# Two-layer transformer: stick-breaking and differential attention, dense then routed-expert feed-forward

A Trainium2 kernel in raw Bass, and a series of changes to it. Each change is traced through the code, then its result is given.

The kernel runs one instruction stream per engine, and explicit semaphores order them. The sync engine loads weight pieces into the seven slots of `raw`; the scalar engine rounds each piece into one of three `w_hi` slots, the vector engine puts the remainder into `w_lo`, and the PE multiplies both and raises `piece_used`. Two layers of attention come first, the dense feed-forward in layer 0, and then a run of expert blocks of 128 rows each, with block 0 and the last block written out and the rest in a loop. An expert block takes 42 pieces over `E_CH` = 7 chunks of hidden columns: gate and up products, a product in `hid`, a transpose through PSUM bank 7 into `he_hi` and `he_lo`, and the down product in banks 4 and 5. Rows for the next block are gathered into banks 1 and 3 and copied to `xe_hi` and `xe_lo`.

## The inputs

The reference program's inputs, by name, type and shape:

~~~text
x: float32 [1, 256, 1024]
w_in: float32 [2, 1024, 3072]
w_out: float32 [2, 1024, 1024]
attn_norm: float32 [2, 1024]
ffn_norm: float32 [2, 1024]
sb_out_norm: float32 [2, 64]
diff_subln: float32 [2, 128]
lambda_q1: float32 [2, 64]
lambda_k1: float32 [2, 64]
lambda_q2: float32 [2, 64]
lambda_k2: float32 [2, 64]
rel_bias: float32 [32, 4]
dense_w_gate: float32 [1, 1024, 2816]
dense_w_up: float32 [1, 1024, 2816]
dense_w_down: float32 [1, 2816, 1024]
router_w: float32 [1, 1024, 8]
expert_w_gate: float32 [1, 8, 1024, 3584]
expert_w_up: float32 [1, 8, 1024, 3584]
expert_w_down: float32 [1, 8, 3584, 1024]
final_norm: float32 [1024]
~~~

## The kernel

This version passes the check below. Parts that the changes do not touch are left out, as marked.

~~~python
from contextlib import ExitStack
import math
import numpy as np
import concourse.bass as bass
from concourse import mybir
F32 = mybir.dt.float32
F32R = mybir.dt.float32r
BF16 = mybir.dt.bfloat16
I32 = mybir.dt.int32
ALU = mybir.AluOpType
ACT = mybir.ActivationFunctionType
AX = mybir.AxisListType
P = 128
D = 1024
S = 256
TT = S // P
KT = D // P
DEPTH = 2
SB_HEADS, DF_HEADS, HD = 8, 4, 64
HALF = SB_HEADS * HD
QKV = 6 * HALF
FD = 2816
FE = 3584
NE = 8
EPS = 1e-6
CH = 512
N_BUCKETS, MAX_DISTANCE = 32, 128
MASKED = -1.0e30
PIECE = 2048
RAW = 7
SPL = 3
D_FULL = FD // CH
D_REST = FD - D_FULL * CH
FT = FD // P
E_CH = FE // CH
PROJ = 12
WOUT = 4
DENSE_GU = 4 * D_FULL + 2
DENSE_DN = FD * D // (P * PIECE)
LAYER1 = PROJ + WOUT + DENSE_GU + DENSE_DN
MOE0 = LAYER1 + PROJ + WOUT
PER_BLOCK = 6 * E_CH
MAX_BLOCKS = S * 2 // P + NE - 1
TAB = MAX_BLOCKS + 1
NOT_CHOSEN = 1000.0
PAIRS = SB_HEADS // 2
ZW = 3 * P
STEPS = DF_HEADS * TT
SIGN = -2 ** 31
C_ID, C_NTRI, C_NONE, C_TRIS, C_ONE, C_IOTA = (P * i for i in range(6))
C_REV = 6 * P
C_E = C_REV + NE
C_LE = C_E + NE
C_B = C_LE + NE * NE
C_OH = C_B + TAB
C_MASKED = C_OH + 384
C_FLIP = C_MASKED + DF_HEADS
C_END = C_FLIP + P
CONSTS = C_OH
# ... lines 60 to 85 left out
def lambda_init(layer):
    return 0.8 - 0.6 * math.exp(-0.3 * layer)
def build(nc, x, w_in, w_out, attn_norm, ffn_norm, sb_out_norm, diff_subln, lambda_q1, lambda_k1,
          lambda_q2, lambda_k2, rel_bias, dense_w_gate, dense_w_up, dense_w_down, router_w,
          expert_w_gate, expert_w_up, expert_w_down, final_norm, consts, out):
    with ExitStack() as ctx:
        def sb(name, shape, dt=F32, stack=ctx):
            return stack.enter_context(nc.sbuf_tensor(name, shape, dt))
        def sem(name):
            return ctx.enter_context(nc.semaphore(name))
# ... lines 96 to 111 left out
        ps = ctx.enter_context(nc.psum_tensor("ps", [P, 8, 512], F32))
# ... lines 113 to 116 left out
            def sp_(name, shape, dt=F32):
                return sb(name, shape, dt, phase)
# ... lines 119 to 149 left out
        with ExitStack() as phase:
            def se(name, shape, dt=F32):
                return sb(name, shape, dt, phase)
            xe_hi = se("xe_hi", [P, KT, P], F32R)
            xe_lo = se("xe_lo", [P, KT, P], F32R)
            rows3 = se("rows3", [P, 3, TT, D], BF16)
            onehot = se("onehot", [P, TT, P], BF16)
            hot32 = se("hot32", [P, TT, P])
            onehotT = se("onehotT", [P, TT, P], F32R)
            he_hi = se("he_hi", [P, 2, 4, P], F32R)
            he_lo = se("he_lo", [P, 2, 4, P], F32R)
            ye_hi = se("ye_hi", [P, D], F32R)
            ye_lo = se("ye_lo", [P, D], F32R)
            sil = se("sil", [P, 2, CH])
            hid = se("hid", [P, 2, CH])
            rT = se("rT", [P, KT, S])
            rw = se("rw", [P, KT, NE])
            lgT = se("lgT", [NE, S])
            lg = se("lg", [P, TT, NE])
            lg2 = se("lg2", [P, TT, NE])
# ... lines 170 to 196 left out
        scratch = nc.dram_tensor("bias_scratch", (DF_HEADS, 384), F32, kind="Internal").ap()
        ident = cst[:, C_ID:C_ID + P]
        neg_tri = cst[:, C_NTRI:C_NTRI + P]
        neg_one = cst[:, C_NONE:C_NONE + P]
        iota = cst[:, C_IOTA:C_IOTA + P]
        raw_in = [sem(f"raw_in{i}") for i in range(RAW)]
        hi_ready, lo_ready, piece_used = sem("hi_ready"), sem("lo_ready"), sem("piece_used")
        x_in = [sem("x_in0"), sem("x_in1")]
        cst_in, small_in, lam_ld, bkt_in = (sem(n) for n in ("cst_in", "small_in", "lam_ld", "bkt_in"))
        ident_in = sem("ident_in")
        rw_in = sem("rw_in")
        gain_first, gain_in = sem("gain_first"), sem("gain_in")
        x_done, tile0_done = [sem("x_done0"), sem("x_done1")], sem("tile0_done")
        eps_done, row_rstd_done = sem("eps_done"), sem("row_rstd_done")
        row_ss_done = sem("row_ss_done")
        ss_done, head_sums, head_rstd_done, sb_rows = (sem(n) for n in ("ss_done", "head_sums", "head_rstd_done", "sb_rows"))
        rows_done = [sem("rows_done0"), sem("rows_done1")]
        t_done, t_hi, t_lo = sem("t_done"), sem("t_hi"), sem("t_lo")
        proj_saved, proj_saved2 = sem("proj_saved"), sem("proj_saved2")
# ... lines 216 to 246 left out
        def halves(view, col):
            return [view[:, 4 * h:4 * h + 4, col:col + CH] for h in range(2)]
# ... lines 249 to 260 left out
        def expert_pieces():
            order = []
            for c in range(E_CH + 1):
                if c < E_CH:
                    order += [("gate", c, 0), ("gate", c, 1), ("up", c, 0), ("up", c, 1)]
                if c > 0:
                    order += [("down", c - 1, 0), ("down", c - 1, 1)]
            return order
        ORDER = expert_pieces()
        assert len(ORDER) == PER_BLOCK and PER_BLOCK % RAW == 0 and PER_BLOCK % SPL == 0
        AT = {k: i for i, k in enumerate(ORDER)}
        ROUNDS = PER_BLOCK // RAW
        def landed(n, b=None):
            return 16 * (n // RAW + 1) if b is None else b * (16 * ROUNDS) + 16 * (n // RAW + 1)
        def nth(n, b=None):
            return n if b is None else b * PER_BLOCK + n
        def split_hi(act, n, b=None):
            act.wait_ge(raw_in[n % RAW], landed(n, b))
            if n >= SPL:
                act.wait_ge(piece_used, nth(n - SPL + 1, b))
            nc.scalar.activation(w_hi[:, n % SPL, :], raw[:, n % RAW, :], ACT.Copy).then_inc(hi_ready, 1)
        def split_lo(dve, n, b=None):
            dve.wait_ge(hi_ready, nth(n + 1, b))
            nc.vector.tensor_tensor(w_lo[:, n % SPL, :], raw[:, n % RAW, :],
                                    w_hi[:, n % SPL, :].bitcast(F32), ALU.subtract).then_inc(lo_ready, 1)
        block = ctx.enter_context(nc.Block())
        @block.sync
        def _(sp):
            for t in range(TT):
                sp.dma_start(xs[:, t, :], x[0, t * P:t * P + P, :]).then_inc(x_in[t], 16)
            def load(n, src, b=None):
                if n >= RAW:
                    sp.wait_ge(lo_ready, nth(n - RAW + 1, b))
                dst = raw[:, n % RAW, :].rearrange("p (k n) -> p k n", n=src.shape[-1])
                sp.dma_start(dst, src).then_inc(raw_in[n % RAW], 16)
            def small_loads():
                sp.dma_start(bkt[:, 0:384], consts[0:N_BUCKETS + 1, C_OH:C_OH + 384]).then_inc(bkt_in, 16)
                sp.dma_start(bkt[0:N_BUCKETS, 384:384 + DF_HEADS], rel_bias[:, :]).then_inc(bkt_in, 16)
                sp.dma_start(bkt[N_BUCKETS:N_BUCKETS + 1, 384:384 + DF_HEADS],
                             consts[N_BUCKETS:N_BUCKETS + 1, C_MASKED:C_FLIP]).then_inc(bkt_in, 16)
                sp.dma_start(flip[:], consts[:, C_FLIP:C_END]).then_inc(bkt_in, 16)
                for i, v in enumerate((lambda_q1, lambda_q2, lambda_k1, lambda_k2)):
                    sp.dma_start(lam_in[:, i], v.rearrange("l d -> (l d)").partition_broadcast(P)).then_inc(lam_ld, 16)
                sp.dma_start(g_sb[:].rearrange("p l d -> p (l d)"),
                             sb_out_norm.rearrange("l d -> (l d)").partition_broadcast(P)).then_inc(small_in, 16)
                sp.dma_start(g_df[:].rearrange("p l d -> p (l d)"),
                             diff_subln.rearrange("l d -> (l d)").partition_broadcast(P)).then_inc(small_in, 16)
            for n, src in enumerate(sources):
                load(n, src)
                if n == 0:
                    sp.dma_start(cst[:, P:CONSTS], consts[:, P:CONSTS]).then_inc(cst_in, 16)
                if n == 1:
                    small_loads()
            def load_block(b, e):
                for i, (kind, c, h) in enumerate(ORDER):
                    if kind == "down":
                        src = edown_v[e, :, 4 * c + 2 * h:4 * c + 2 * h + 2, :]
                    else:
                        src = (egate_v if kind == "gate" else eup_v)[e, :, 4 * h:4 * h + 4, c * CH:c * CH + CH]
                    load(MOE0 + i, src.rearrange("e p k n -> (e p) k n"), b)
            load_block(0, slice(0, 1))
            sp.wait_ge(tab_done, 1)
            final = sp.value_load(nbi[0:1, 0:1], min_val=3, max_val=MAX_BLOCKS - 1)
            with sp.Fori(1, final + 1) as b:
                load_block(b, bass.ds(sp.value_load(ebi[0:1, bass.ds(b, 1)], min_val=0, max_val=NE - 1), 1))
            for t in range(TT):
                sp.wait_ge(out_rows, t + 1)
                sp.dma_start(out[0, t * P:t * P + P, :], hn[:, t, :]).then_inc(out_sent, 16)
            sp.wait_ge(out_sent, 16 * TT)
        @block.gpsimd
        def _(pool):
            norms = [attn_norm[0], ffn_norm[0], attn_norm[1], ffn_norm[1], final_norm]
            def load_gain(m):
                pool.wait_ge(rows_done[1], [None, 1, 3, 4, 6][m])
                pool.dma_start(gain[:], norms[m].partition_broadcast(P)).then_inc(gain_in, 16)
            pool.wait_ge(vrow_done, 1)
            pool.dma_start(scratch, vrow[:]).then_inc(scratch_done, 16)
            pool.wait_ge(scratch_done, 16)
            pool.dma_start(bias_up, bass.AP(scratch.tensor, 0, [[1, P], [384, DF_HEADS], [1, S]])).then_inc(bias_in, 16)
            def causal(tile, parity):
                for h in range(2):
                    v = tile[:, parity, h].rearrange("p (a q) -> p a q", q=P)[:, 0:3:2, :]
                    last = nc.gpsimd.affine_select(out=v, in_=v, compare_op=ALU.is_gt, fill=0.0, base=0,
                                                   pattern=[[0, 2], [1, P]], channel_multiplier=-1)
                return last
            for l in range(DEPTH):
                for g in range(PAIRS):
                    i = PAIRS * l + g
                    pool.wait_ge(sp_done, i + 1)
                    causal(spl, g % 2).then_inc(spm_done, 1)
                    pool.wait_ge(a_done, i + 1)
                    causal(att, g % 2).then_inc(am_done, 1)
                    if g == 0 and l == 0:
                        load_gain(1)
                pool.wait_ge(sbo_saved, l + 1)
                pool.wait_ge(small_in, 16 * 2)
                for t in range(TT):
                    h = hn[:, t, 0:HALF].rearrange("p (h d) -> p h d", d=HD)
                    nc.gpsimd.tensor_tensor(h, h, g_sb[:, l, :].unsqueeze(1).to_broadcast([P, SB_HEADS, HD]),
                                            ALU.mult).then_inc(sb_rows, 1)
                if l == 0:
                    load_gain(2)
                    load_gain(3)
            pool.wait_ge(piece_used, MOE0)
            pool.dma_start(rw[:], router_w[0].rearrange("(k p) e -> p k e", p=P)).then_inc(rw_in, 16)
            for t in range(TT):
                pool.wait_ge(rows_done[t], 6)
                nc.gpsimd.tensor_copy(rows3[:, 0, t], hn[:, t]).then_inc(part_done, 1)
            pool.wait_ge(part_done, TT + 1)
            nc.gpsimd.tensor_tensor(rows3[:, 2], hn[:], rows3[:, 1], ALU.subtract).then_inc(rest_done, 1)
            load_gain(4)
        @block.tensor
        def _(pe):
            def mm3(o, s_hi, s_lo, m_hi, m_lo, start, stop):
                pe.matmul(o, s_hi, m_hi, start=start, stop=False, skip_group_check=True)
                pe.matmul(o, s_hi, m_lo, start=False, stop=False, skip_group_check=True)
                return pe.matmul(o, s_lo, m_hi, start=False, stop=stop, skip_group_check=True)
            def piece(n, b=None):
                pe.wait_ge(lo_ready, nth(n + 1, b))
                return w_hi[:, n % SPL, :], w_lo[:, n % SPL, :]
            def columns_out(n, bank, half, k_tiles=4, width=CH):
                hi, lo = piece(n)
                for ct in range(width // P):
                    o = ps[:, bank + ct // 2, (ct % 2) * S:(ct % 2) * S + S]
                    for k in range(k_tiles):
                        kk = k_tiles * half + k
                        c0 = k * width + ct * P
                        last = mm3(o, hi[:, c0:c0 + P], lo[:, c0:c0 + P], aT_hi[:, kk, :], aT_lo[:, kk, :],
                                   start=(kk == 0 and ct % 2 == 0), stop=(kk == KT - 1))
                last.then_inc(piece_used, 1)
            def rows_out(n, bank, half, ends=False):
                hi, lo = piece(n)
                for t in range(TT):
                    for k in range(4):
                        kk = 4 * half + k
                        last = mm3(ps[:, bank + t, :], aT_hi[:, kk, t * P:t * P + P], aT_lo[:, kk, t * P:t * P + P],
                                   hi[:, k * CH:k * CH + CH], lo[:, k * CH:k * CH + CH],
                                   start=(kk == 0), stop=(kk == KT - 1))
                    if ends and t == 0:
                        last.then_inc(tile0_done, 1)
                last.then_inc(piece_used, 1)
            def turn_rows(r, banks=range(4)):
                for t in range(TT):
                    if len(banks) == 4:
                        pe.wait_ge(rows_done[t], r + 1)
                    for j in banks:
                        for q in range(2):
                            last = pe.transpose(ps[:, 4 + j, (2 * q + t) * P:(2 * q + t) * P + P],
                                                hn[:, t, (2 * j + q) * P:(2 * j + q) * P + P], ident)
                        if t == TT - 1:
                            last.then_inc(t_done, 1)
            pe.wait_ge(ident_in, 16)
            for l in range(DEPTH):
                n0 = LAYER1 * l
                turn_rows(3 * l)
                if l == 0:
                    pe.wait_ge(cst_in, 16)
                def project(u, bank):
                    for half in range(2):
                        if u == 0:
                            pe.wait_ge(t_lo, 12 * l + 2 + 2 * half)
                        (rows_out if u in (2, 5) else columns_out)(n0 + 2 * u + half, bank, half)
                def z_pair(g):
                    for m in range(2):
                        q = qk_sb[HD * m:HD * m + HD, g, :]
                        k = qk_sb[HD * m:HD * m + HD, 4 + g, :]
# ... lines 427 to 450 left out
                if l == 0:
                    pe.wait_ge(bkt_in, 64)
                    pe.matmul(ps[0:DF_HEADS, 7, 0:384], bkt[:, 384:384 + DF_HEADS], bkt[:, 0:384],
                              start=True, stop=True).then_inc(vrow_mm, 1)
# ... lines 455 to 494 left out
                def turn_weights(j):
                    pe.wait_ge(w_done, STEPS * l + j + 1)
                    if j >= 2:
                        pe.wait_ge(wt_saved, STEPS * l + j - 1)
                    for kb in range(j % 2 + 1):
                        last = pe.transpose(ps[:, 2 + j % 2, kb * P:kb * P + P], wd[:, j % 2, kb * P:kb * P + P], ident)
                    last.then_inc(wt_done, 1)
# ... lines 502 to 587 left out
            def gather(count):
                pe.wait_ge(hot_ready, count)
                for j in range(2):
                    for q in range(4):
                        k = 4 * j + q
                        for t in range(TT):
                            for part in range(3):
                                last = pe.matmul(ps[:, 1 + 2 * j, q * P:q * P + P], rows3[:, part, t, k * P:k * P + P],
                                                 onehot[:, t, :], start=(t == 0 and part == 0), stop=(t == 1 and part == 2),
                                                 skip_group_check=True)
                    last.then_inc(ga_done, 1)
            def scatter(t, bank=6):
                for c in range(2):
                    for part in (ye_hi, ye_lo):
                        last = pe.matmul(ps[:, bank + c, :], onehotT[:, t, :], part[:, c * CH:c * CH + CH],
                                         start=(part is ye_hi), stop=(part is ye_lo), skip_group_check=True)
                last.then_inc(sc_done[t], 1)
            def expert_block(b, first, last_block=False):
                def expert_in(kind, c, half):
                    n = MOE0 + AT[(kind, c, half)]
                    hi, lo = piece(n, b)
                    if kind == "gate" and c == 0:
                        pe.wait_ge(ga_lo, b * 2 + half + 1)
                    bank = (0 if kind == "gate" else 2) + c % 2
                    for k in range(4):
                        kk = 4 * half + k
                        last = mm3(ps[:, bank, :], xe_hi[:, kk, :], xe_lo[:, kk, :], hi[:, k * CH:k * CH + CH],
                                   lo[:, k * CH:k * CH + CH], start=(kk == 0), stop=(kk == KT - 1))
                    last.then_inc(piece_used, 1)
                def turn_hidden(c):
                    pe.wait_ge(ehid_done, b * E_CH + c + 1)
                    for f in range(4):
                        last = pe.transpose(ps[:, 7, f * P:f * P + P], hid[:, c % 2, f * P:f * P + P], ident)
                    last.then_inc(et_done, 1)
                def expert_down(c, half):
                    hi, lo = piece(MOE0 + AT[("down", c, half)], b)
                    if half == 0:
                        pe.wait_ge(eh_lo, b * E_CH + c + 1)
                    for f in range(2):
                        ff = 2 * half + f
                        for o in range(2):
                            at = f * D + o * CH
                            last = mm3(ps[:, 4 + o, :], he_hi[:, c % 2, ff, :], he_lo[:, c % 2, ff, :], hi[:, at:at + CH], lo[:, at:at + CH],
                                       start=(c == 0 and ff == 0), stop=(c == E_CH - 1 and ff == 3))
                    last.then_inc(piece_used, 1)
                for c in range(E_CH + 1):
                    if c < E_CH:
                        expert_in("gate", c, 0)
                        expert_in("gate", c, 1)
                    if c == 0 and not first:
                        pe.wait_ge(y_lo, b)
                        pe.wait_ge(hot_saved, b)
                        scatter(0)
                    if c == 1 and not first:
                        pe.wait_ge(sc_added[1], b)
                    if 0 < c < E_CH:
                        turn_hidden(c - 1)
                    if c == 2:
                        for t in range(TT):
                            last = pe.transpose(ps[:, 6, t * P:t * P + P], hot32[:, t, :], ident)
                        last.then_inc(hot_t, 1)
                    if c == E_CH - 1 and not last_block:
                        gather(b + 2)
                    if c < E_CH:
                        expert_in("up", c, 0)
                        expert_in("up", c, 1)
                    if c == 0 and not first:
                        pe.wait_ge(sc_added[0], b)
                        scatter(1)
                    if c > 0:
                        expert_down(c - 1, 0)
                        if c == E_CH - 1:
                            turn_hidden(c)
                        expert_down(c - 1, 1)
            pe.wait_ge(rest_done, 2)
            gather(1)
            expert_block(0, True)
            pe.wait_ge(tab_done, 1)
            final = pe.value_load(nbi[0:1, 0:1], min_val=3, max_val=MAX_BLOCKS - 1)
            with pe.Fori(1, final) as b:
                expert_block(b, False)
            expert_block(final, False, last_block=True)
            blocks = final + 1
            pe.wait_ge(y_lo, blocks)
            pe.wait_ge(hot_saved, blocks)
            scatter(0)
            scatter(1, 0)
        @block.scalar
        def _(act):
            act.dma_start(cst[:, C_ID:C_ID + P], consts[:, C_ID:C_ID + P]).then_inc(ident_in, 16)
            act.dma_start(gain[:], attn_norm[0].partition_broadcast(P)).then_inc(gain_first, 16)
            steps = [0]
            def link(ins):
                steps[0] += 1
                ins.then_inc(act_chain, 1)
                act.wait_ge(act_chain, steps[0])
            def copy(dst, src, scale=1.0):
                return nc.scalar.activation(dst, src, ACT.Copy, scale=scale)
            def both(banks):
                return banks.rearrange("p a s -> p (a s)")
            def inverse_root(dst, ln, sums, size):
                link(nc.scalar.activation(ln, sums, ACT.Ln, scale=1.0 / size, bias=eps[:, 0:1]))
                return nc.scalar.activation(dst, ln, ACT.Exp, scale=-0.5)
# ... lines 691 to 700 left out
            def turned(r, banks=range(4)):
                for j in banks:
                    act.wait_ge(t_done, 4 * r + j + 1)
                    dst, done = (rT, rT_done) if r == 5 else (aT_hi, t_hi)
                    copy(both(dst[:, 2 * j:2 * j + 2, :]), ps[:, 4 + j, :]).then_inc(done, 1)
            nc.scalar.preload_act_table_set("natural_log_exp_and_others")
            for l in range(DEPTH):
# ... lines 708 to 719 left out
                def stay_logs(g):
                    act.wait_ge(absz_done, PAIRS * l + g + 1)
                    a = ab[:, g % 2].rearrange("p h q -> p (h q)")
                    link(nc.scalar.activation(a, a, ACT.Exp))
                    nc.scalar.activation(a, a, ACT.Ln, bias=1.0).then_inc(ln_done, 1)
                def weights(g):
                    act.wait_ge(tri_done, PAIRS * l + g + 1)
                    bank = (4, 2)[g % 2]
                    nc.scalar.activation(att[:, g % 2], ps[:, bank:bank + 2, 0:ZW], ACT.Exp).then_inc(a_done, 1)
                split_hi(act, n0 + 3)
                split_hi(act, n0 + 4)
                copy(both(qk_sb[:, 0:4, :]), both(ps[:, 0:2, :]), HD ** -0.5).then_inc(proj_saved, 1)
                split_hi(act, n0 + 5)
                if l == 0:
# ... lines 734 to 738 left out
                act.wait_ge(piece_used, n0 + 6)
                copy(both(v_sb[:]), both(ps[:, 0:2, :])).then_inc(proj_saved, 1)
                weights(0)
                split_hi(act, n0 + 8)
                stay_logs(1)
                split_hi(act, n0 + 9)
                split_hi(act, n0 + 10)
                copy(both(qk_df[:, 0:4, :]), both(ps[:, 0:2, :]), HD ** -0.5).then_inc(proj_saved, 1)
                weights(1)
                stay_logs(2)
                split_hi(act, n0 + 11)
                split_hi(act, n0 + 12)
                copy(both(qk_df[:, 4:8, :]), both(ps[:, 0:2, :])).then_inc(proj_saved, 1)
                weights(2)
                stay_logs(3)
                split_hi(act, n0 + 13)
                def exponentials(s):
                    act.wait_ge(mx_done, STEPS * l + s + 1)
                    for c in range(2):
                        z = zb[:, s % 4, c, 0:P * (s % 2 + 1)]
                        last = nc.scalar.activation(z, z, ACT.Exp, bias=mx[:, s % 3, c:c + 1], accum_out=es[:, s % 3, c:c + 1])
                    last.then_inc(e_done, 1)
# ... lines 761 to 764 left out
                act.wait_ge(pv_done, PAIRS * (l + 1))
                nc.scalar.activation(sq, both(ps[:, 6:8, :]), ACT.Square).then_inc(ss_done, 1)
                for i in range(2, STEPS + 3):
                    if i == 2:
# ... lines 769 to 772 left out
                    if j >= 0:
                        act.wait_ge(wt_done, STEPS * l + j + 1)
                        copy(wT[:, j % 2, 0:P * (j % 2 + 1)], ps[:, 2 + j % 2, 0:P * (j % 2 + 1)]).then_inc(wt_saved, 1)
                    if 3 <= i < STEPS:
                        exponentials(i)
                    if i == STEPS + 1:
                        turned(3 * l + 1, range(2))
                act.wait_ge(pvd_done, l + 1)
                nc.scalar.activation(sq, both(ps[:, 6:8, :]), ACT.Square).then_inc(ss_done, 1)
                act.wait_ge(head_sums, 2 * l + 2)
                inverse_root(head_rstd[:, 0:8], head_ln[:, 0:8], head_ss[:, 0:8], 2 * HD).then_inc(head_rstd_done, 1)
# ... lines 784 to 790 left out
                if l == 0:
                    for n in range(D_FULL + 1):
# ... lines 793 to 802 left out
                        h = hn[:, n % 2, 0:width]
                        nc.scalar.activation(h, both(ps[:, bank:bank + 2, :])[:, 0:width], ACT.Silu).then_inc(silu_done, 1)
                        if last_chunk:
                            split_hi(act, PROJ + WOUT + DENSE_GU + 2)
                        act.wait_ge(hid_done, n + 1)
                        copy(both(hT_hi[:, 4 * n:4 * n + width // S, :]), h).then_inc(hT_hi_done, 1)
                    for i in range(PROJ + WOUT + DENSE_GU + 3, LAYER1 + 2):
                        split_hi(act, i)
                    nc.scalar.preload_act_table_set("natural_log_exp_and_others")
            act.wait_ge(rest_done, 1)
            copy(rows3[:, 1], hn[:]).then_inc(part_done, 1)
            act.wait_ge(gap_done, 1)
            nc.scalar.activation(ed[:], dm[:], ACT.Exp).then_inc(ge_done, 1)
            nc.scalar.preload_act_table(ACT.Silu)
            def gathered(count):
                for j in range(2):
                    act.wait_ge(ga_done, (count - 1) * 2 + j + 1)
                    copy(both(xe_hi[:, 4 * j:4 * j + 4, :]), ps[:, 1 + 2 * j, :]).then_inc(ga_hi, 1)
            def output_hi(b):
                act.wait_ge(piece_used, nth(MOE0, b))
                copy(ye_hi[:], both(ps[:, 4:6, :])).then_inc(y_hi, 1)
            def expert_block(b, first, last_block=False):
                def hi_of(kind, c, half):
                    if not (first and AT[(kind, c, half)] < SPL):
                        split_hi(act, MOE0 + AT[(kind, c, half)], b)
                def silu(c):
                    act.wait_ge(piece_used, nth(MOE0 + AT[("up", c, 1)] + 1, b))
                    nc.scalar.activation(sil[:, c % 2, :], ps[:, c % 2, :], ACT.Silu).then_inc(esilu_done, 1)
                for c in range(E_CH + 1):
                    if c < E_CH:
                        hi_of("gate", c, 0)
                    if c < 2:
                        hi_of("gate", c, 1)
                    if c > 0:
                        silu(c - 1)
                    elif not first:
                        output_hi(b)
                    if 2 <= c < E_CH:
                        hi_of("gate", c, 1)
                    if c < E_CH:
                        hi_of("up", c, 0)
                        hi_of("up", c, 1)
                    else:
                        hi_of("down", c - 1, 0)
                    if c > 0:
                        act.wait_ge(et_done, b * E_CH + c)
                        copy(both(he_hi[:, (c - 1) % 2]), ps[:, 7, :]).then_inc(eh_hi, 1)
                        if c < E_CH:
                            hi_of("down", c - 1, 0)
                        hi_of("down", c - 1, 1)
                    if c == E_CH and not last_block:
                        gathered(b + 2)
            gathered(1)
            expert_block(0, True)
            act.wait_ge(tab_done, 1)
            final = act.value_load(nbi[0:1, 0:1], min_val=3, max_val=MAX_BLOCKS - 1)
            with act.Fori(1, final) as b:
                expert_block(b, False)
            expert_block(final, False, last_block=True)
            blocks = final + 1
            nc.scalar.preload_act_table_set("natural_log_exp_and_others")
# ... lines 864 to 866 left out
        def _(dve):
            steps = [0]
            def link(ins):
                steps[0] += 1
                ins.then_inc(dve_chain, 1)
                dve.wait_ge(dve_chain, steps[0])
            V = nc.vector
            def both(banks):
                return banks.rearrange("p a s -> p (a s)")
            def mean_square(v, sums, size):
                return V.tensor_scalar(v, sums, 1.0 / size, EPS, ALU.mult, ALU.add)
            def refine(fine, y, v, tmp):
                link(V.scalar_tensor_tensor(out=tmp, in0=y, scalar=-0.5, in1=y, op0=ALU.mult, op1=ALU.mult))
                link(V.tensor_tensor(fine, tmp, v, ALU.mult))
                link(V.scalar_tensor_tensor(out=fine, in0=fine, scalar=1.5, in1=y, op0=ALU.add, op1=ALU.mult))
# ... lines 882 to 892 left out
            def turned(r, banks=range(4)):
                for j in banks:
                    dve.wait_ge(t_hi, 4 * r + j + 1)
                    V.tensor_tensor(both(aT_lo[:, 2 * j:2 * j + 2, :]), ps[:, 4 + j, :],
                                    both(aT_hi[:, 2 * j:2 * j + 2, :]).bitcast(F32), ALU.subtract).then_inc(t_lo, 1)
            V.memset(eps[:], EPS).then_inc(eps_done, 1)
            for l in range(DEPTH):
# ... lines 900 to 907 left out
                def minus_abs(g):
                    dve.wait_ge(z_done, PAIRS * l + g + 1)
                    dve.wait_ge(z0_done, PAIRS * l + g + 1)
                    bank = (4, 2)[g % 2]
                    V.tensor_scalar(ab[:, g % 2].bitcast(I32), ps[:, bank:bank + 2, 0:ZW].bitcast(I32), SIGN, None,
                                    ALU.bitwise_or).then_inc(absz_done, 1)
                def softplus(g):
                    dve.wait_ge(ln_done, PAIRS * l + g + 1)
                    bank = (4, 2)[g % 2]
                    V.scalar_tensor_tensor(out=spl[:, g % 2], in0=ps[:, bank:bank + 2, 0:ZW], scalar=0.0, in1=ab[:, g % 2],
                                           op0=ALU.max, op1=ALU.add).then_inc(sp_done, 1)
                if l == 0:
                    dve.wait_ge(lam_ld, 16 * 4)
                    link(V.tensor_tensor(lam_pr[:], lam_in[:, 0:2], lam_in[:, 2:4], ALU.mult))
                    V.tensor_reduce(lam_s[:], lam_pr[:], AX.X, ALU.add).then_inc(lam_sum, 1)
                split_lo(dve, n0 + 3)
                split_lo(dve, n0 + 4)
                if l == 0:
                    dve.wait_ge(vrow_mm, 1)
                    V.tensor_copy(vrow[:], ps[0:DF_HEADS, 7, 0:384]).then_inc(vrow_done, 1)
                dve.wait_ge(piece_used, n0 + 4)
                V.tensor_copy(both(qk_sb[:, 4:8, :]), both(ps[:, 2:4, :])).then_inc(proj_saved2, 1)
                split_lo(dve, n0 + 5)
                minus_abs(0)
# ... lines 932 to 939 left out
                if l == 0:
                    dve.wait_ge(bias_mm, 1)
                    V.tensor_copy(bias[:].rearrange("p h k -> p (h k)"), both(ps[:, 6:8, :])).then_inc(bias_done, 1)
                minus_abs(1)
                split_lo(dve, n0 + 8)
# ... lines 945 to 972 left out
                def rows(c0, t, n_heads):
                    return hn[:, t, c0:c0 + HALF].rearrange("p (h d) -> p h d", h=n_heads)
                def over_d(a, n_heads):
                    return a.unsqueeze(2).to_broadcast([P, n_heads, HALF // n_heads])
                scores(0)
                dve.wait_ge(piece_used, n0 + 12)
                V.tensor_copy(both(v_df[:]), both(ps[:, 0:2, :])).then_inc(v_df_saved, 1)
                if l == 0:
                    dve.wait_ge(small_in, 16 * 2)
                    for i in range(DEPTH):
                        V.tensor_scalar(g_df[:, i, :], g_df[:, i, :], 1.0 - lambda_init(i), None, ALU.mult)
# ... lines 984 to 1016 left out
                for t in range(TT):
                    V.tensor_tensor(rows(HALF, t, DF_HEADS), rows(HALF, t, DF_HEADS),
                                    g_df[:, l, :].unsqueeze(1).to_broadcast([P, DF_HEADS, 2 * HD]), ALU.mult).then_inc(rows_done[t], 1)
                split_lo(dve, n0 + 15)
                turned(3 * l + 1, range(2, 4))
# ... lines 1022 to 1035 left out
                if l == 0:
# ... lines 1037 to 1039 left out
                    for n in range(D_FULL + 1):
# ... lines 1041 to 1050 left out
                        h = hn[:, n % 2, 0:width]
                        V.tensor_tensor(h, h, both(ps[:, bank:bank + 2, :])[:, 0:width], ALU.mult).then_inc(hid_done, 1)
                        if last_chunk:
                            split_lo(dve, PROJ + WOUT + DENSE_GU + 2)
                        dve.wait_ge(hT_hi_done, n + 1)
                        V.tensor_tensor(both(hT_lo[:, 4 * n:4 * n + width // S, :]), h,
                                        both(hT_hi[:, 4 * n:4 * n + width // S, :]).bitcast(F32),
                                        ALU.subtract).then_inc(hT_lo_done, 1)
                    for i in range(PROJ + WOUT + DENSE_GU + 3, LAYER1 + 1):
                        split_lo(dve, i)
                    for t in range(TT):
                        if t == 0:
                            dve.wait_ge(tile0_done, 2)
                        else:
                            dve.wait_ge(piece_used, LAYER1)
                        V.tensor_tensor(xs[:, t, :], xs[:, t, :], both(ps[:, 2 * t:2 * t + 2, :]), ALU.add).then_inc(x_done[t], 1)
                    for t in range(TT):
                        normalise(2, t)
# ... lines 1069 to 1071 left out
            dve.wait_ge(t_done, 24)
            V.tensor_tensor(hn[:], hn[:], rows3[:, 0], ALU.subtract).then_inc(rest_done, 1)
            def row(a, width=NE):
                return cst[:, a:a + width]
            def over_e(a):
                return a.unsqueeze(2).to_broadcast([P, TT, NE])
# ... lines 1078 to 1090 left out
            V.tensor_tensor(chosen[:], oh1[:], oh2[:], ALU.add).then_inc(chosen_done, 1)
            V.tensor_tensor(dm[:], m2[:], m1[:], ALU.subtract).then_inc(gap_done, 1)
            dve.wait_ge(pos_done, 1)
            link(V.tensor_scalar(posm0[:].rearrange("p t e -> p (t e)"), ps[:, 1, 0:TT * NE], NOT_CHOSEN, None, ALU.add))
# ... lines 1095 to 1097 left out
            def one_hot(places):
                for t in range(TT):
                    last = V.tensor_scalar(onehot[:, t, :], iota, places(t), None, ALU.is_equal)
                last.then_inc(hot_ready, 1)
                for t in range(TT):
                    V.tensor_scalar(hot32[:, t, :], iota, places(t), None, ALU.is_equal)
# ... lines 1104 to 1131 left out
            def block_columns():
                for t in range(TT):
                    for i, (table, res) in enumerate(((posm, sel0), (gg, gate))):
                        link(V.tensor_tensor(tmpb[:, i, t], cm[:], table[:, t, :].unsqueeze(1).to_broadcast([P, TAB, NE]), ALU.mult))
                        link(V.tensor_reduce(res[:, t, :], tmpb[:, i, t], AX.X, ALU.add))
                    link(V.scalar_tensor_tensor(out=sel[:, t, :], in0=local[:], scalar=-float(P), in1=sel0[:, t, :],
                                                op0=ALU.mult, op1=ALU.add))
            def gathered(halves_before):
                for j in range(2):
                    dve.wait_ge(ga_hi, halves_before + j + 1)
                    V.tensor_tensor(both(xe_lo[:, 4 * j:4 * j + 4, :]), ps[:, 1 + 2 * j, :],
                                    both(xe_hi[:, 4 * j:4 * j + 4, :]).bitcast(F32), ALU.subtract).then_inc(ga_lo, 1)
            def output_lo(b):
                dve.wait_ge(y_hi, b)
                V.tensor_tensor(ye_lo[:], both(ps[:, 4:6, :]), ye_hi[:].bitcast(F32), ALU.subtract).then_inc(y_lo, 1)
            def add_back(b, t, bank=6):
                dve.wait_ge(sc_done[t], b)
                return V.scalar_tensor_tensor(out=xs[:, t, :], in0=both(ps[:, bank:bank + 2, :]),
                                              scalar=gate[:, t, bass.ds(b - 1, 1)], in1=xs[:, t, :], op0=ALU.mult, op1=ALU.add)
            def expert_block(b, first, last_block=False):
                def lo_of(kind, c, half):
                    if not (first and AT[(kind, c, half)] < SPL):
                        split_lo(dve, MOE0 + AT[(kind, c, half)], b)
                for c in range(E_CH + 1):
                    if c < E_CH:
                        lo_of("gate", c, 0)
                    if c < 2:
                        lo_of("gate", c, 1)
                    if c > 0:
                        dve.wait_ge(esilu_done, b * E_CH + c)
                        V.tensor_tensor(hid[:, (c - 1) % 2, :], sil[:, (c - 1) % 2, :], ps[:, 2 + (c - 1) % 2, :],
                                        ALU.mult).then_inc(ehid_done, 1)
                    elif not first:
                        output_lo(b)
                    if c == 1 and not first:
                        add_back(b, 1).then_inc(sc_added[1], 1)
                    if 2 <= c < E_CH:
                        lo_of("gate", c, 1)
                    if c < E_CH:
                        lo_of("up", c, 0)
                        if c == 0 and not first:
                            add_back(b, 0).then_inc(sc_added[0], 1)
                        lo_of("up", c, 1)
                    else:
                        lo_of("down", c - 1, 0)
                    if c > 0:
                        dve.wait_ge(eh_hi, b * E_CH + c)
                        V.tensor_tensor(both(he_lo[:, (c - 1) % 2]), ps[:, 7, :], both(he_hi[:, (c - 1) % 2]).bitcast(F32),
                                        ALU.subtract).then_inc(eh_lo, 1)
                    if c == 2:
                        dve.wait_ge(hot_t, b + 1)
                        V.tensor_copy(onehotT[:].rearrange("p t s -> p (t s)"), ps[:, 6, 0:TT * P]).then_inc(hot_saved, 1)
                    if first and c == 1:
                        gates()
                    if first and c == 2:
                        block_list()
                    if first and c == 3:
                        block_columns()
                    if c == 4 and not last_block:
                        one_hot(lambda t: sel[:, t, bass.ds(b + 1, 1)])
                    if 0 < c < E_CH:
                        lo_of("down", c - 1, 0)
                    if c > 0:
                        lo_of("down", c - 1, 1)
                    if c == E_CH and not last_block:
                        gathered(b * 2 + 2)
            gathered(0)
            expert_block(0, True)
            dve.wait_ge(tab_done, 1)
            final = dve.value_load(nbi[0:1, 0:1], min_val=3, max_val=MAX_BLOCKS - 1)
            with dve.Fori(1, final) as b:
                expert_block(b, False)
            expert_block(final, False, last_block=True)
            blocks = final + 1
            output_lo(blocks)
# ... lines 1207 to 1210 left out
_INS = ["x", "w_in", "w_out", "attn_norm", "ffn_norm", "sb_out_norm", "diff_subln", "lambda_q1", "lambda_k1",
        "lambda_q2", "lambda_k2", "rel_bias", "dense_w_gate", "dense_w_up", "dense_w_down", "router_w",
        "expert_w_gate", "expert_w_up", "expert_w_down", "final_norm"]
def kernel(**inputs):
# ... lines 1215 to 1219 left out
    args = [nc.dram_tensor(n, a.shape, mybir.dt.from_np(a.dtype), kind="ExternalInput").ap() for n, a in arrays.items()]
    out = nc.dram_tensor("out_x", (1, S, D), F32, kind="ExternalOutput").ap()
# ... lines 1222 to 1225 left out
~~~

## The check

Each version is built for the chip and then run in the instruction-level simulator with its race detector on. The run must end, and the outputs must be finite and agree with the reference within bounds. A version can fail by a data race (a PSUM bank conflict among them), a semaphore race, a deadlock, NaN or inf, wrong values, a read of memory that it has not written, or a refusal by the build. The simulator fills memory that was never written with NaN and refuses most reads of bytes that still belong to an earlier tile.

## Change 1, to the kernel above

~~~diff
--- before.py
+++ after.py
@@ -674,8 +674,8 @@
             scatter(1, 0)
         @block.scalar
         def _(act):
-            act.dma_start(cst[:, C_ID:C_ID + P], consts[:, C_ID:C_ID + P]).then_inc(ident_in, 16)
             act.dma_start(gain[:], attn_norm[0].partition_broadcast(P)).then_inc(gain_first, 16)
+            act.dma_start(cst[:], consts[:, 0:CONSTS]).then_inc(cst_in, 16)
             steps = [0]
             def link(ins):
                 steps[0] += 1
~~~

The scalar queue's first constants load, which brought only the identity columns and counted on `ident_in`, becomes a load of all of `cst` counted on `cst_in`, issued after the `gain` load. Two things are to be checked: whether `pe.wait_ge(ident_in, 16)` has an increment that satisfies it, and whether the loads counted on `cst_in` are ordered where they write the same columns of `cst`.

The removed load was the one that ended in `.then_inc(ident_in, 16)`; the load in its place raises `cst_in`. `pe.wait_ge(ident_in, 16)` stays ahead of the first `turn_rows`, so the PE loses the increment it waits for. That is a fault of its own: the PE would stop there.

`CONSTS` is 860, and the new scalar load writes columns 0 to 859 of `cst`. The sync stream still issues `sp.dma_start(cst[:, P:CONSTS], consts[:, P:CONSTS]).then_inc(cst_in, 16)`, which writes columns 128 to 859. Before it stand the two `x` loads and `load(0, src)`, which does not wait since 0 is below `RAW`; before the scalar load stands only the `gain` load.

So 732 columns have two writers on two queues with no wait between them, and the Trainium skill's DMA page allows only a completion semaphore to order such transfers. This race is met first, at the start of both streams. The bytes are equal, so on a chip the overlap alone would leave `cst` right, but the PE would still hang.

Verdict: it fails with a data race.

Result: the version failed with a data race.

~~~text
RaceCondition: Single-core race (core 0)
WRITE(cst) without proper synchronization with prior op WRITE(cst) that updates cst_in to 16, but this WRITE only waited on cst_in >= 0. Both are SDMA packets (numbered per (queue, engine) ring, over the whole run, in the order their producers registered them): prior is packets on HWDGE queue of Activation (qActDynamicHW) engines 0,1,2,3,4,5,6,7,8,9,10,11,12,13,14,15 (#1 on engine 0); current is packets on HWDGE queue of SP (qSPDynamicHW) engines 0,1,2,3,4,5,6,7,8,9,10,11,12,13,14,15 (#3 on engine 0): different DMA queues, and nothing but a waited semaphore orders packets across queues. Remedy [cut]
[cut]
~~~

## Change 2, to the kernel above

~~~diff
--- before.py
+++ after.py
@@ -156,8 +156,8 @@
             onehot = se("onehot", [P, TT, P], BF16)
             hot32 = se("hot32", [P, TT, P])
             onehotT = se("onehotT", [P, TT, P], F32R)
-            he_hi = se("he_hi", [P, 2, 4, P], F32R)
-            he_lo = se("he_lo", [P, 2, 4, P], F32R)
+            he_hi = se("he_hi", [P, 4, P], F32R)
+            he_lo = se("he_lo", [P, 4, P], F32R)
             ye_hi = se("ye_hi", [P, D], F32R)
             ye_lo = se("ye_lo", [P, D], F32R)
             sil = se("sil", [P, 2, CH])
@@ -627,7 +627,7 @@
                         ff = 2 * half + f
                         for o in range(2):
                             at = f * D + o * CH
-                            last = mm3(ps[:, 4 + o, :], he_hi[:, c % 2, ff, :], he_lo[:, c % 2, ff, :], hi[:, at:at + CH], lo[:, at:at + CH],
+                            last = mm3(ps[:, 4 + o, :], he_hi[:, ff, :], he_lo[:, ff, :], hi[:, at:at + CH], lo[:, at:at + CH],
                                        start=(c == 0 and ff == 0), stop=(c == E_CH - 1 and ff == 3))
                     last.then_inc(piece_used, 1)
                 for c in range(E_CH + 1):
@@ -640,7 +640,7 @@
                         scatter(0)
                     if c == 1 and not first:
                         pe.wait_ge(sc_added[1], b)
-                    if 0 < c < E_CH:
+                    if c > 0:
                         turn_hidden(c - 1)
                     if c == 2:
                         for t in range(TT):
@@ -656,8 +656,6 @@
                         scatter(1)
                     if c > 0:
                         expert_down(c - 1, 0)
-                        if c == E_CH - 1:
-                            turn_hidden(c)
                         expert_down(c - 1, 1)
             pe.wait_ge(rest_done, 2)
             gather(1)
@@ -844,9 +842,11 @@
                         hi_of("up", c, 1)
                     else:
                         hi_of("down", c - 1, 0)
+                        if not last_block:
+                            gathered(b + 2)
                     if c > 0:
                         act.wait_ge(et_done, b * E_CH + c)
-                        copy(both(he_hi[:, (c - 1) % 2]), ps[:, 7, :]).then_inc(eh_hi, 1)
+                        copy(both(he_hi[:]), ps[:, 7, :]).then_inc(eh_hi, 1)
                         if c < E_CH:
                             hi_of("down", c - 1, 0)
                         hi_of("down", c - 1, 1)
@@ -1174,10 +1174,11 @@
                         lo_of("up", c, 1)
                     else:
                         lo_of("down", c - 1, 0)
+                        if not last_block:
+                            gathered(b * 2 + 2)
                     if c > 0:
                         dve.wait_ge(eh_hi, b * E_CH + c)
-                        V.tensor_tensor(both(he_lo[:, (c - 1) % 2]), ps[:, 7, :], both(he_hi[:, (c - 1) % 2]).bitcast(F32),
-                                        ALU.subtract).then_inc(eh_lo, 1)
+                        V.tensor_tensor(both(he_lo[:]), ps[:, 7, :], both(he_hi[:]).bitcast(F32), ALU.subtract).then_inc(eh_lo, 1)
                     if c == 2:
                         dve.wait_ge(hot_t, b + 1)
                         V.tensor_copy(onehotT[:].rearrange("p t s -> p (t s)"), ps[:, 6, 0:TT * P]).then_inc(hot_saved, 1)
@@ -1193,8 +1194,6 @@
                         lo_of("down", c - 1, 0)
                     if c > 0:
                         lo_of("down", c - 1, 1)
-                    if c == E_CH and not last_block:
-                        gathered(b * 2 + 2)
             gathered(0)
             expert_block(0, True)
             dve.wait_ge(tab_done, 1)
~~~

The change reduces `he_hi` and `he_lo` to one slot, turns every hidden chunk early in the next step, and adds earlier `gathered` calls, dropping the vector engine's later one. Two things are to be checked: whether each `he_hi` write follows the last `expert_down` read of the previous chunk, and whether the scalar engine's `gathered` calls match, in `ga_hi` counts, those of the vector engine.

On the PE, step `c` runs `turn_hidden(c - 1)` behind the previous step's `expert_down` and ahead of its own. The scalar copy into `he_hi` waits for `et_done` from that turn's last transpose. The Trainium skill's TensorE page states that matmuls complete in program order, so each rewrite follows the previous chunk's reads. This place holds.

In step 7 the scalar engine now calls `gathered(b + 2)` twice, before the `he_hi` copy and after `hi_of("down", c - 1, 1)`; the vector engine calls `gathered(b * 2 + 2)` once. In block 0 the first scalar call takes `ga_hi` from 2 to 4, and at 3 the vector engine subtracts from bank 1. The second scalar call waits for `ga_done` 3, long reached, and reads bank 1 again.

Between its calls the scalar engine waits for `et_done` 7, which reaches back to the multiply behind `ehid_done` 7, issued before that subtract, and for an older piece. The two reads of bank 1 are unordered, a collision by the skill's PSUM page. The surplus also meets block 1's `ga_hi` waits early, but that lies a block later.

Verdict: it fails with a data race.

Result: the version failed with a data race.

~~~text
PsumBankConflict: PSUM bank conflict (core 0): Activation READ(ps) and the earlier DVE READ(ps) both use PSUM bank 1, partitions 0-31, and nothing orders them: the earlier instruction is DVE instruction #412 and engine Activation is only synchronized with DVE instructions through #410. Two engines may not access one 2048-byte PSUM bank within the same 32-partition quadrant at the same time, reads included and whether or not their bytes overlap (here partitions 0-127 on DVE and 0-127 on Activation): the bank is one single-ported RAM per partition and the hardware does not arbitrate. On trn2 the NEFF runs to completion and NRT reports TRAINIUM_NC_ERROR_TYPE_PSUM_COLLISION (NRT_EXEC_COMPLETED_WITH_ERR, code 1004), a colliding read can return corrupted data and a colliding Activation or DVE write is mostly dropped; measured for every pairing of a PE write, an Activation read or write and a DVE read or write in one block, clean across quadrants and across banks. Order the two with a semaphore wait, or put them on different banks. (neuron-cc's scheduler fences such pairs, in a pass concourse does not run; Tile serializes the accesses to each PSUM bank.)
[cut]
~~~

## Change 3, to the kernel above

~~~diff
--- before.py
+++ after.py
@@ -156,8 +156,8 @@
             onehot = se("onehot", [P, TT, P], BF16)
             hot32 = se("hot32", [P, TT, P])
             onehotT = se("onehotT", [P, TT, P], F32R)
-            he_hi = se("he_hi", [P, 2, 4, P], F32R)
-            he_lo = se("he_lo", [P, 2, 4, P], F32R)
+            he_hi = se("he_hi", [P, 4, P], F32R)
+            he_lo = se("he_lo", [P, 4, P], F32R)
             ye_hi = se("ye_hi", [P, D], F32R)
             ye_lo = se("ye_lo", [P, D], F32R)
             sil = se("sil", [P, 2, CH])
@@ -627,7 +627,7 @@
                         ff = 2 * half + f
                         for o in range(2):
                             at = f * D + o * CH
-                            last = mm3(ps[:, 4 + o, :], he_hi[:, c % 2, ff, :], he_lo[:, c % 2, ff, :], hi[:, at:at + CH], lo[:, at:at + CH],
+                            last = mm3(ps[:, 4 + o, :], he_hi[:, ff, :], he_lo[:, ff, :], hi[:, at:at + CH], lo[:, at:at + CH],
                                        start=(c == 0 and ff == 0), stop=(c == E_CH - 1 and ff == 3))
                     last.then_inc(piece_used, 1)
                 for c in range(E_CH + 1):
@@ -640,7 +640,7 @@
                         scatter(0)
                     if c == 1 and not first:
                         pe.wait_ge(sc_added[1], b)
-                    if 0 < c < E_CH:
+                    if c > 0:
                         turn_hidden(c - 1)
                     if c == 2:
                         for t in range(TT):
@@ -656,8 +656,6 @@
                         scatter(1)
                     if c > 0:
                         expert_down(c - 1, 0)
-                        if c == E_CH - 1:
-                            turn_hidden(c)
                         expert_down(c - 1, 1)
             pe.wait_ge(rest_done, 2)
             gather(1)
@@ -844,14 +842,14 @@
                         hi_of("up", c, 1)
                     else:
                         hi_of("down", c - 1, 0)
+                        if not last_block:
+                            gathered(b + 2)
                     if c > 0:
                         act.wait_ge(et_done, b * E_CH + c)
-                        copy(both(he_hi[:, (c - 1) % 2]), ps[:, 7, :]).then_inc(eh_hi, 1)
+                        copy(both(he_hi[:]), ps[:, 7, :]).then_inc(eh_hi, 1)
                         if c < E_CH:
                             hi_of("down", c - 1, 0)
                         hi_of("down", c - 1, 1)
-                    if c == E_CH and not last_block:
-                        gathered(b + 2)
             gathered(1)
             expert_block(0, True)
             act.wait_ge(tab_done, 1)
@@ -1174,10 +1172,11 @@
                         lo_of("up", c, 1)
                     else:
                         lo_of("down", c - 1, 0)
+                        if not last_block:
+                            gathered(b * 2 + 2)
                     if c > 0:
                         dve.wait_ge(eh_hi, b * E_CH + c)
-                        V.tensor_tensor(both(he_lo[:, (c - 1) % 2]), ps[:, 7, :], both(he_hi[:, (c - 1) % 2]).bitcast(F32),
-                                        ALU.subtract).then_inc(eh_lo, 1)
+                        V.tensor_tensor(both(he_lo[:]), ps[:, 7, :], both(he_hi[:]).bitcast(F32), ALU.subtract).then_inc(eh_lo, 1)
                     if c == 2:
                         dve.wait_ge(hot_t, b + 1)
                         V.tensor_copy(onehotT[:].rearrange("p t s -> p (t s)"), ps[:, 6, 0:TT * P]).then_inc(hot_saved, 1)
@@ -1193,8 +1192,6 @@
                         lo_of("down", c - 1, 0)
                     if c > 0:
                         lo_of("down", c - 1, 1)
-                    if c == E_CH and not last_block:
-                        gathered(b * 2 + 2)
             gathered(0)
             expert_block(0, True)
             dve.wait_ge(tab_done, 1)
~~~

The change reduces `he_hi` and `he_lo` to one slot, turns every hidden chunk early in the next step, and moves `gathered` on both engines ahead of the last chunk's copy. Two things are to be checked: whether `he_hi` and `he_lo` are rewritten only after `expert_down` has read the previous chunk, and whether `gathered` rewrites `xe_hi` and `xe_lo` only after the block's last read.

In step `c` of block `b`, with `E_CH` 7, `turn_hidden(c - 1)` raises `et_done` to `b * 7 + c`. The scalar copy into `he_hi` waits for that count and raises `eh_hi`; the vector subtract into `he_lo` waits for `eh_hi` and raises `eh_lo`; `expert_down(c - 1, 0)` waits for `eh_lo`. The next turn stands behind `expert_down(c - 1, 1)` on the PE, whose matmuls complete in program order, as the Trainium skill's TensorE page states. The next `et_done` therefore follows every read of the single slot. Steps 1 to 7 give seven increments per block, the number the waits count.

The block's last read of `xe_hi` and `xe_lo` is `expert_in("up", c, 1)` at `c` = 6, piece 37 of `ORDER`. In step 7 `silu(c - 1)` waits for `piece_used` past that piece before the scalar engine reaches `gathered(b + 2)`, and the vector call follows `ga_hi`. The PE ran `gather(b + 2)` in step 6, ahead of the up pieces, so `ga_done` depends on nothing later. `ga_lo` gains two per block, as `expert_in` awaits.

Verdict: it passes the check.

Result: the version passed the check.

## Change 4, on top of change 3

~~~diff
--- before.py
+++ after.py
@@ -203,7 +203,6 @@
         hi_ready, lo_ready, piece_used = sem("hi_ready"), sem("lo_ready"), sem("piece_used")
         x_in = [sem("x_in0"), sem("x_in1")]
         cst_in, small_in, lam_ld, bkt_in = (sem(n) for n in ("cst_in", "small_in", "lam_ld", "bkt_in"))
-        ident_in = sem("ident_in")
         rw_in = sem("rw_in")
         gain_first, gain_in = sem("gain_first"), sem("gain_in")
         x_done, tile0_done = [sem("x_done0"), sem("x_done1")], sem("tile0_done")
@@ -293,24 +292,8 @@
                     sp.wait_ge(lo_ready, nth(n - RAW + 1, b))
                 dst = raw[:, n % RAW, :].rearrange("p (k n) -> p k n", n=src.shape[-1])
                 sp.dma_start(dst, src).then_inc(raw_in[n % RAW], 16)
-            def small_loads():
-                sp.dma_start(bkt[:, 0:384], consts[0:N_BUCKETS + 1, C_OH:C_OH + 384]).then_inc(bkt_in, 16)
-                sp.dma_start(bkt[0:N_BUCKETS, 384:384 + DF_HEADS], rel_bias[:, :]).then_inc(bkt_in, 16)
-                sp.dma_start(bkt[N_BUCKETS:N_BUCKETS + 1, 384:384 + DF_HEADS],
-                             consts[N_BUCKETS:N_BUCKETS + 1, C_MASKED:C_FLIP]).then_inc(bkt_in, 16)
-                sp.dma_start(flip[:], consts[:, C_FLIP:C_END]).then_inc(bkt_in, 16)
-                for i, v in enumerate((lambda_q1, lambda_q2, lambda_k1, lambda_k2)):
-                    sp.dma_start(lam_in[:, i], v.rearrange("l d -> (l d)").partition_broadcast(P)).then_inc(lam_ld, 16)
-                sp.dma_start(g_sb[:].rearrange("p l d -> p (l d)"),
-                             sb_out_norm.rearrange("l d -> (l d)").partition_broadcast(P)).then_inc(small_in, 16)
-                sp.dma_start(g_df[:].rearrange("p l d -> p (l d)"),
-                             diff_subln.rearrange("l d -> (l d)").partition_broadcast(P)).then_inc(small_in, 16)
             for n, src in enumerate(sources):
                 load(n, src)
-                if n == 0:
-                    sp.dma_start(cst[:, P:CONSTS], consts[:, P:CONSTS]).then_inc(cst_in, 16)
-                if n == 1:
-                    small_loads()
             def load_block(b, e):
                 for i, (kind, c, h) in enumerate(ORDER):
                     if kind == "down":
@@ -333,6 +316,17 @@
             def load_gain(m):
                 pool.wait_ge(rows_done[1], [None, 1, 3, 4, 6][m])
                 pool.dma_start(gain[:], norms[m].partition_broadcast(P)).then_inc(gain_in, 16)
+            pool.dma_start(bkt[:, 0:384], consts[0:N_BUCKETS + 1, C_OH:C_OH + 384]).then_inc(bkt_in, 16)
+            pool.dma_start(bkt[0:N_BUCKETS, 384:384 + DF_HEADS], rel_bias[:, :]).then_inc(bkt_in, 16)
+            pool.dma_start(bkt[N_BUCKETS:N_BUCKETS + 1, 384:384 + DF_HEADS],
+                           consts[N_BUCKETS:N_BUCKETS + 1, C_MASKED:C_FLIP]).then_inc(bkt_in, 16)
+            pool.dma_start(flip[:], consts[:, C_FLIP:C_END]).then_inc(bkt_in, 16)
+            for i, v in enumerate((lambda_q1, lambda_q2, lambda_k1, lambda_k2)):
+                pool.dma_start(lam_in[:, i], v.rearrange("l d -> (l d)").partition_broadcast(P)).then_inc(lam_ld, 16)
+            pool.dma_start(g_sb[:].rearrange("p l d -> p (l d)"),
+                           sb_out_norm.rearrange("l d -> (l d)").partition_broadcast(P)).then_inc(small_in, 16)
+            pool.dma_start(g_df[:].rearrange("p l d -> p (l d)"),
+                           diff_subln.rearrange("l d -> (l d)").partition_broadcast(P)).then_inc(small_in, 16)
             pool.wait_ge(vrow_done, 1)
             pool.dma_start(scratch, vrow[:]).then_inc(scratch_done, 16)
             pool.wait_ge(scratch_done, 16)
@@ -409,12 +403,10 @@
                                                 hn[:, t, (2 * j + q) * P:(2 * j + q) * P + P], ident)
                         if t == TT - 1:
                             last.then_inc(t_done, 1)
-            pe.wait_ge(ident_in, 16)
+            pe.wait_ge(cst_in, 16)
             for l in range(DEPTH):
                 n0 = LAYER1 * l
                 turn_rows(3 * l)
-                if l == 0:
-                    pe.wait_ge(cst_in, 16)
                 def project(u, bank):
                     for half in range(2):
                         if u == 0:
@@ -672,8 +664,8 @@
             scatter(1, 0)
         @block.scalar
         def _(act):
-            act.dma_start(cst[:, C_ID:C_ID + P], consts[:, C_ID:C_ID + P]).then_inc(ident_in, 16)
             act.dma_start(gain[:], attn_norm[0].partition_broadcast(P)).then_inc(gain_first, 16)
+            act.dma_start(cst[:], consts[:, 0:CONSTS]).then_inc(cst_in, 16)
             steps = [0]
             def link(ins):
                 steps[0] += 1
~~~

The change loads `cst` with one DMA on the scalar queue, drops `ident_in` for an earlier PE wait on `cst_in`, and moves the small loads from sync to the start of the gpsimd stream. Two things are to be checked: whether every reader of `cst` is ordered behind `cst_in` reaching 16, and whether `bkt_in`, `lam_ld` and `small_in` reach their awaited counts without depending on `vrow_done`.

`act.dma_start(cst[:], consts[:, 0:CONSTS]).then_inc(cst_in, 16)` stands behind one other DMA and no wait. It writes columns 0 to 859, those of the two removed loads, and its 16 is the full count. `pe.wait_ge(cst_in, 16)` precedes the first `turn_rows`, so the PE's reads of `ident`, `neg_tri` and `neg_one` come after it. The vector engine's `row` and `one_hot` stand behind `dve.wait_ge(t_done, 24)`, and `t_done` is raised by transposes behind the PE's wait.

On gpsimd, four loads bring `bkt_in` to 64, the count in `pe.wait_ge(bkt_in, 64)`. Four `lam_in` loads bring `lam_ld` to 64, awaited as `16 * 4`. The `g_sb` and `g_df` loads bring `small_in` to 32, awaited as `16 * 2`. Each wait equals the whole sum, so it passes only when all its loads have landed.

All ten loads stand before `pool.wait_ge(vrow_done, 1)`. The vector engine raises `vrow_done` after `vrow_mm`, which the PE raises after `bkt_in` 64. That chain starts at the loads and never leads back to them.

Verdict: it passes the check.

Result: the version passed the check.

## Change 5, on top of change 3

~~~diff
--- before.py
+++ after.py
@@ -640,7 +640,7 @@
                         scatter(0)
                     if c == 1 and not first:
                         pe.wait_ge(sc_added[1], b)
-                    if c > 0:
+                    if 0 < c < E_CH:
                         turn_hidden(c - 1)
                     if c == 2:
                         for t in range(TT):
~~~

The change restricts the `turn_hidden(c - 1)` call of each PE step to `0 < c < E_CH`, where it ran for every `c > 0`. Two things are to be checked: whether `et_done` reaches every count that the scalar engine awaits in a block, and whether `expert_down` of the last chunk finds that chunk's values in `he_hi` and `he_lo`.

With `E_CH` 7, the call now runs for `c` from 1 to 6 and turns chunks 0 to 5. In the version it starts from, chunk 6 was turned by this same call at `c` = 7. Block 0 therefore raises `et_done` to 6. In step 7 the scalar engine waits `act.wait_ge(et_done, b * E_CH + c)`, which is 7.

The circle closes as follows. The scalar copy that would raise `eh_hi` to 7 stands behind that wait. The vector engine waits for `eh_hi` 7 before the subtract that raises `eh_lo` to 7. The PE stands in `expert_down(c - 1, 0)`, waiting for `eh_lo` 7. The next transpose that raises `et_done` is `turn_hidden(c - 1)` in block 1, behind the PE's own wait. The slot still holds chunk 5, but the PE never gets to read it as chunk 6.

Sync stops too. `MOE0` is 65, and the vector engine has split block 0's pieces through index 40, so `lo_ready` is 106. Block 1's load at `i` = 6 waits for `nth(n - RAW + 1, b)`, which is 107. Sync, scalar, vector and PE are parked, and gpsimd has come to the end of its stream.

Verdict: it deadlocks.

Result: the version deadlocked.

~~~text
DeadlockException: Deadlock detected!
simulate(): machine quiescent with 43 timeline(s) still parked — deadlock:
  core 0 I-345: parked on SemWait { wait: SyncWait { sync_type: semaphore, id: 108, ant_name: Some("lo_ready"), wait_mode: sem_ge_reg, wait_value: None, wait_reg: Some("SP_tmp_342") }, receive_overhead_ns: 0 }
  core 0 I-4310: parked on DeviceAcquire { device: Engine { engine: PE, component: WAIT_STAGE }, role: OTHER, parts: DeviceParts { mask: 65535, mode: 0 } }
  core 0 I-4310: parked on SemWait { wait: SyncWait { sync_type: semaphore, id: 187, ant_name: Some("eh_lo"), wait_mode: sem_ge_imm, wait_value: Some(7), wait_reg: None }, receive_overhead_ns: 29 }
  core 0 I-4311: parked on DeviceAcquire { device: Engine { engine: PE, component: WAIT_STAGE }, role: OTHER, parts: DeviceParts { mask: 65535, mode: 0 } }
[cut]
~~~
